# A change to a kernel

A Trainium2 kernel in raw Bass. Each change is traced through the code before it is run; then its result is given, and at the end why.

## The inputs

From the reference program:

~~~python
D_MODEL = 1024
BATCH = 1
SEQ = 1024
DEPTH = 1
HEAD_DIM = 64
BLOCK = 128
NEG_INF = -1e30
A_HEADS = 8
A_KV_HEADS = 2
A_WINDOW = 128
B_HEADS = 8
B_PATTERNS = ((128, 1), (512, 4), (2048, 16))
C_HEADS = 8
IDX_HEADS = 4
IDX_DIM = 64
TOPK_MAX = 256
D_HEADS = 8
N_BRANCH = 4
BRANCH_WIDTH = 8 * HEAD_DIM
N_ALIBI_HEADS = A_HEADS + B_HEADS + C_HEADS
D_FF = 2816
CONV_WIDTH = 3
LN_EPS = 1e-5
DEEPNORM_ALPHA = (2 * DEPTH) ** 0.25
DEEPNORM_BETA = (8 * DEPTH) ** -0.25
IN_SPLIT_SIZES = (
    A_HEADS * HEAD_DIM, A_KV_HEADS * HEAD_DIM, A_KV_HEADS * HEAD_DIM,
    B_HEADS * HEAD_DIM, B_HEADS * HEAD_DIM, B_HEADS * HEAD_DIM,
    C_HEADS * HEAD_DIM, HEAD_DIM, HEAD_DIM, IDX_HEADS * IDX_DIM, IDX_DIM, IDX_HEADS,
    D_HEADS * HEAD_DIM, D_HEADS * HEAD_DIM, D_HEADS * HEAD_DIM, D_HEADS,
)
IN_WIDTH = sum(IN_SPLIT_SIZES)
kernel_name = "hybrid_gated_parallel_mixer_deepnorm"
_drawn_inputs = setup_inputs
def setup_inputs(seed: int = 0) -> dict:
    key = jax.random.key(seed)
    ks = jax.random.split(key, 17)
    nrm = lambda k, shape, scale: jax.random.normal(k, shape, jnp.float32) * scale
    return {
        "x": nrm(ks[0], (BATCH, SEQ, D_MODEL), 1.0),
        "w_in": nrm(ks[1], (DEPTH, D_MODEL, IN_WIDTH), D_MODEL ** -0.5),
        "b_forget": jnp.linspace(1.0, 6.0, D_HEADS, dtype=jnp.float32)[None] + nrm(ks[2], (DEPTH, D_HEADS), 0.1),
        "sinks": nrm(ks[3], (DEPTH, A_HEADS), 0.5),
        "w_branch": nrm(ks[4], (DEPTH, N_BRANCH, BRANCH_WIDTH, D_MODEL), BRANCH_WIDTH ** -0.5),
        "w_gate": nrm(ks[5], (DEPTH, D_MODEL, N_BRANCH * D_MODEL), D_MODEL ** -0.5),
        "b_gate": nrm(ks[6], (DEPTH, N_BRANCH * D_MODEL), 0.1),
        "w_out": nrm(ks[7], (DEPTH, D_MODEL, D_MODEL), DEEPNORM_BETA * D_MODEL ** -0.5),
        "ln1_g": 1.0 + nrm(ks[8], (DEPTH, D_MODEL), 0.02),
        "ln1_b": nrm(ks[9], (DEPTH, D_MODEL), 0.02),
        "w_up": nrm(ks[10], (DEPTH, D_MODEL, D_FF), D_MODEL ** -0.5),
        "w_ffn_gate": nrm(ks[11], (DEPTH, D_MODEL, D_FF), D_MODEL ** -0.5),
        "conv_w": nrm(ks[12], (DEPTH, CONV_WIDTH, D_FF), CONV_WIDTH ** -0.5),
        "conv_b": nrm(ks[13], (DEPTH, D_FF), 0.02),
        "w_down": nrm(ks[14], (DEPTH, D_FF, D_MODEL), DEEPNORM_BETA * D_FF ** -0.5),
        "ln2_g": 1.0 + nrm(ks[15], (DEPTH, D_MODEL), 0.02),
        "ln2_b": nrm(ks[16], (DEPTH, D_MODEL), 0.02),
    }
def setup_inputs(seed=0):
    import zlib
    import numpy as np
    out = dict(_drawn_inputs(seed))
    spreads = {}
    factors = {'sinks': 6.62,
     'b_gate': 7.101,
     'ln1_g': 2.854,
     'ln1_b': 2.708,
     'conv_b': 8.0,
     'ln2_g': 2.863,
     'ln2_b': 2.858}
    for name, (base, spread) in spreads.items():
        noise = np.random.default_rng([zlib.crc32(name.encode()), seed]).standard_normal(out[name].shape)
        drawn = base * np.exp(spread * noise) if base else spread * noise
        out[name] = jnp.asarray(drawn.astype(out[name].dtype))
    for name, factor in factors.items():
        out[name] = (out[name] * factor).astype(out[name].dtype)
    return out
~~~

## The kernel

This version passes the check below. Parts that the changes do not touch are left out, as marked.

~~~python
import math
from contextlib import ExitStack
import numpy as np
import concourse.bass as bass
from concourse import mybir
F32 = mybir.dt.float32
F32R = mybir.dt.float32r
BF16 = mybir.dt.bfloat16
U32 = mybir.dt.uint32
U8 = mybir.dt.uint8
ALU = mybir.AluOpType
ACT = mybir.ActivationFunctionType
P = 128
D_MODEL = 1024
SEQ = 1024
NTOK = SEQ // P
NKT = D_MODEL // P
HALF = 512
HD = 64
# ... lines 20 to 28 left out
A, B, C, D = range(4)
# ... lines 30 to 41 left out
SC_COLS = 0
for _i in range(FIRST_TOPK, NTOK):
    SC_OFF[_i] = SC_COLS
# ... lines 45 to 51 stand in the diff
    def __init__(self):
        self.n = 0
    def next(self, k=1):
        self.n += k
        return self.n
def units_of(branch, pr):
    out = []
    for e in range(2):
        for i in range(NTOK):
            k0 = max(i - 1, 0) if branch == A else 0
# ... lines 62 to 68 stand in the diff
        if br == A:
            out += [("k", A, 0), ("v", A, 0)]
        if br == B:
            out += [("lncount",)]
        for pr in range(HEADS // 2):
# ... lines 74 to 80 left out
def pieces(n, size=HALF):
    return [(s, min(size, n - s)) for s in range(0, n, size)]
def build_layer(nc, x, w_in, b_forget, sinks, w_branch, w_gate, b_gate, w_out, ln1_g, ln1_b,
                w_up, w_ffn_gate, conv_w, conv_b, w_down, ln2_g, ln2_b, out):
    STEPS = steps()
    ctx = ExitStack()
    def sem(name):
        return ctx.enter_context(nc.semaphore(name))
    def sb(name, shape, dt=F32, scope=ctx):
        return scope.enter_context(nc.sbuf_tensor(name, shape, dt))
    with ctx:
        act_hi = sb("act_hi", [P, NKT, SEQ], F32R)
        act_lo = sb("act_lo", [P, NKT, SEQ], F32R)
# ... lines 94 to 97 left out
        ident = sb("ident", [P, P])
        gate_bias = sb("gate_bias", [P, 4 * NKT])
        convw = sb("convw", [P, NCONV, NFF])
        convb = sb("convb", [P, NFF])
        stat = sb("stat", [P, 64])
        mixer = ExitStack()
# ... lines 104 to 116 stand in the diff
        iw_t = sb("iw_t", [P, NTOK, IDX_HEADS], F32, mixer)
# ... lines 118 to 124 stand in the diff
        conv_s = sb("conv_s", [P, SEQ], F32, ffn)
        gelu_s = sb("gelu_s", [P, SEQ], F32, ffn)
        ffn.close()
# ... lines 128 to 131 left out
        obank2 = ctx.enter_context(nc.psum_tensor("obank2", [P, 1024], F32))
        chunk = [chunk2[:, 0:HALF], chunk2[:, HALF:1024]]
        obank = [obank2[:, 0:HALF], obank2[:, HALF:1024]]
# ... lines 135 to 142 left out
        pair_full = sem("pair_full")
        pair_free = sem("pair_free")
        chunk_full = sem("chunk_full")
        chunk_free = sem("chunk_free")
        obank_full = sem("obank_full")
        obank_free = sem("obank_free")
        act_part = sem("act_part")
        vec_step = sem("vec_step")
# ... lines 151 to 161 left out
        xres_loaded = [sem(f"xres_loaded{k}") for k in range(2)]
        split_done = sem("split_done")
        ln_loaded = sem("ln_loaded")
# ... lines 165 to 170 stand in the diff
            "p (t c) -> p t c", c=P)
        o_hi, o_lo = heads[:, 0:4, :], heads[:, 4:8, :]
        tile_released = []
        def w_tile(src, c0, cols, kt=NKT):
            return src.rearrange("(k p) c -> p k c", p=P)[:, 0:kt, c0:c0 + cols]
        def ring_sources(step):
# ... lines 177 to 189 left out
            if kind == "merge":
                br, res = step[1], []
# ... lines 192 to 210 left out
        def _(pe):
            ring, pairs, chunks, obanks, pvs = Tally(), Tally(), Tally(), Tally(), Tally()
            splits, probs = Tally(), Tally()
            def next_pair():
                u = pairs.next() - 1
                if u >= 2:
                    pe.wait_ge(pair_free, u - 1)
                return pair[u % 2]
            def next_chunk():
                u = chunks.next() - 1
                if u >= 2:
                    pe.wait_ge(chunk_free, u - 1)
                return chunk[u % 2]
            def weights(kt, cols):
                g = ring.next() - 1
                pe.wait_ge(hi_ready, g + 1)
# ... lines 227 to 232 stand in the diff
                    for k in range(kt):
# ... lines 234 to 239 stand in the diff
                for c in range(2):
                    t = next_chunk()
                    for j in range(4):
                        last = nc.tensor.transpose(t[:, j * P:(j + 1) * P],
                                                   src[:, (4 * c + j) * P:(4 * c + j + 1) * P], ident[:])
                    last.then_inc(chunk_full, 1)
            def stacked_scores(q, k_hi, k_lo, n, mask_at=None):
                dst = next_pair()
                for s, m in pieces(n):
                    masked = mask_at is not None and s <= mask_at < s + m
                    nc.tensor.matmul(dst[:, s:s + m], q, k_hi[:, s:s + m], start=True, stop=False)
                    last = nc.tensor.matmul(dst[:, s:s + m], q, k_lo[:, s:s + m], start=False, stop=not masked)
                    if masked:
# ... lines 253 to 259 stand in the diff
                    kv = {A: h // 4, C: 0}.get(br, e)
                    stacked_scores(heads[:, e, i * P:(i + 1) * P],
                                   heads[:, 2 + 2 * kv, k0 * P:k0 * P + n], heads[:, 3 + 2 * kv, k0 * P:k0 * P + n],
                                   n, i * P if br == D else None)
                def transposes(u):
                    n = units[u][4]
                    pe.wait_ge(prob_ready, probs.next())
                    for s, m in pieces(n):
# ... lines 268 to 274 stand in the diff
                    kv = {A: h // 4, C: 0}.get(br, e)
                    if i % 4 == 0:
                        o = obanks.next() - 1
                        if o >= 2:
                            pe.wait_ge(obank_free, o - 1)
                    dst = obank[(obanks.n - 1) % 2][:, (i % 4) * P:(i % 4 + 1) * P]
                    nkb = n // P
                    for s, m in pieces(n):
                        c = pvs.next() - 1
                        pe.wait_ge(chunk_free, chunk_base[u] + s // HALF + 1)
                        for j in range(m // P):
                            kb = s // P + j
                            v = v_view1[:, k0 + kb, :] if br == C else v_view[:, k0 + kb, kv, :]
                            for w, part in enumerate((pt_hi, pt_lo)):
                                last = nc.tensor.matmul(dst, v, part[:, c % PT_SLOTS, j * P:(j + 1) * P],
                                                        start=(kb == 0 and w == 0),
                                                        stop=(kb == nkb - 1 and w == 1))
                        if s + m < n or i % 4 != 3:
# ... lines 293 to 315 stand in the diff
                        if t % 2 == 0:
                            pe.wait_ge(x_loaded[t // 2], 16)
                        for c in range(2):
                            dst = next_chunk()
                            for j in range(4):
                                k = 4 * c + j
                                last = nc.tensor.transpose(dst[:, j * P:(j + 1) * P],
                                                           mid[:, t, k * P:(k + 1) * P], ident[:])
# ... lines 324 to 336 stand in the diff
                    for i in range(FIRST_TOPK, NTOK):
                        for h in range(IDX_HEADS):
# ... lines 339 to 350 stand in the diff
                elif kind == "outproj":
                    for dt in range(NKT):
                        project(act_hi, act_lo)
                        if dt >= 1:
                            pe.wait_ge(pair_free, pairs.n - 1)
                            transpose_tokens(prob[:, (dt - 1) % 2, :])
                    pe.wait_ge(pair_free, pairs.n)
                    transpose_tokens(prob[:, (NKT - 1) % 2, :])
                elif kind == "ln1":
                    for t in range(NTOK):
                        pe.wait_ge(split_done, splits.next())
                        for c in range(2):
                            dst = next_chunk()
                            for j in range(4):
                                k = 4 * c + j
                                last = nc.tensor.transpose(dst[:, j * P:(j + 1) * P],
                                                           mid[:, t, k * P:(k + 1) * P], ident[:])
                            last.then_inc(chunk_full, 1)
                    pe.wait_ge(chunk_free, chunks.n)
# ... lines 370 to 448 left out
        def _(act):
            ring, pairs, chunks, obanks, pts, mine = Tally(), Tally(), Tally(), Tally(), Tally(), Tally()
            vparts = Tally()
            def split_weights(n=1):
                for _ in range(n):
                    g = ring.next() - 1
                    kt, cols = ring_list[g]
# ... lines 456 to 461 left out
            def ahead():
                if ring.n < len(ring_list):
                    split_weights()
            def pair_in():
                u = pairs.next() - 1
                act.wait_ge(pair_full, u + 1)
                return pair[u % 2]
            def chunk_in():
                c = chunks.next() - 1
                act.wait_ge(chunk_full, c + 1)
                return chunk[c % 2]
            def part(dst, src, func=ACT.Copy, **kw):
                nc.scalar.activation(dst, src, func, **kw).then_inc(act_part, 1)
            def attention(br, pr):
                units = units_of(br, pr)
# ... lines 477 to 483 stand in the diff
                        last = nc.scalar.activation(stat[:, 8 + u % 4:9 + u % 4], sink[:, h:h + 1], ACT.Exp,
                                                    bias=stat[:, u % 4:u % 4 + 1])
                    last.then_inc(exp_done, 1)
                def pt(u):
                    h, e, i, k0, n = units[u]
                    for s, m in pieces(n):
                        t = chunk_in()
                        c = pts.next() - 1
                        if c >= PT_SLOTS:
                            what, value = pt_released[c - PT_SLOTS]
                            act.wait_ge({"pv": pv_used, "bank": obank_full}[what], value)
                        part(pt_hi[:, c % PT_SLOTS, 0:m], t[:, 0:m])
                def outputs(u):
                    if units[u][2] % 4 != 3:
                        return
                    o = obanks.next() - 1
# ... lines 500 to 515 stand in the diff
                kind = step[0]
                if kind == "x":
# ... lines 518 to 535 left out
                elif kind in ("ik", "kv_c"):
# ... lines 537 to 539 left out
                    if kind == "kv_c":
                        for c in range(2):
                            t = chunk_in().rearrange("p (t c) -> p t c", c=P)
                            part(v_view1[:, 4 * c:4 * c + 4, 0:HD], t[:, :, HD:P])
                    else:
                        chunks.next(2)
# ... lines 546 to 554 stand in the diff
                    rows = slice(HD, HD + HEADS)
                    act.wait_ge(vec_part, vparts.next())
                    nc.scalar.activation(prob[rows, 0, :], prob[rows, 0, :], ACT.Exp, scale=-1.0
# ... lines 558 to 561 left out
                elif kind == "scores":
                    act.wait_ge(c_ready, 1)
                    act.dma_start(c_dram, prob[HD:HD + HEADS, 0, :]).then_inc(c_stored, 16)
                    n_s = 0
                    for i in range(FIRST_TOPK, NTOK):
                        n = (i + 1) * P
                        for h in range(IDX_HEADS):
# ... lines 569 to 571 left out
                            else:
                                act.wait_ge(pair_free, pairs.n - 2)
# ... lines 574 to 577 left out
                elif kind == "osplit":
                    for k in range(4):
                        act.wait_ge(obank_free, obanks.n)
                        part(o_hi[:, k, :], o_t[:, k, :])
# ... lines 582 to 592 stand in the diff
                    for k in range(NKT):
                        act.wait_ge(pair_free, pairs.n)
                        part(act_hi[:, k, :], mid[:, k, :])
                elif kind == "outproj":
                    act.wait_ge(split_done, len(BRANCH_ORDER) + 1)
                    act.dma_start(ln1_gb[:, 0, :], ln1_g[0].partition_broadcast(P)).then_inc(ln_loaded, 16)
                    act.dma_start(ln1_gb[:, 1, :], ln1_b[0].partition_broadcast(P)).then_inc(ln_loaded, 16)
                    for dt in range(NKT):
                        if dt >= 2:
                            act.wait_ge(chunk_free, chunks.n - 2)
# ... lines 603 to 618 left out
                            x1_hi(t - 1)
                    x1_hi(NTOK - 1)
# ... lines 621 to 631 stand in the diff
                        ahead()
                elif kind == "down":
                    for half in range(2):
                        for k in range(NFF):
# ... lines 636 to 638 left out
                            else:
                                act.wait_ge(pair_free, pairs.n)
# ... lines 641 to 651 left out
        def _(pool):
# ... lines 653 to 657 left out
            def split_weights(n=1):
                for _ in range(n):
                    g = ring.next() - 1
                    kt, cols = ring_list[g]
# ... lines 662 to 682 left out
            nc.gpsimd.tensor_scalar(sink_neg[:], sink[:], -1.0, None, ALU.mult).then_inc(consts_ready, 1)
            for step in STEPS:
# ... lines 685 to 691 stand in the diff
                    split_weights(len(ring_sources(step)))
        @block.vector
        def _(dve):
            pairs, chunks, obanks, parts, own_steps = Tally(), Tally(), Tally(), Tally(), Tally()
            pts, exps_done, cb = Tally(), Tally(), Tally()
            def own(ins):
                ins.then_inc(vec_step, 1)
                dve.wait_ge(vec_step, own_steps.next())
            def pair_in():
                u = pairs.next() - 1
                dve.wait_ge(pair_full, u + 1)
                return pair[u % 2]
            def chunk_in():
                c = chunks.next() - 1
                dve.wait_ge(chunk_full, c + 1)
                return chunk[c % 2]
            def act_wrote():
                dve.wait_ge(act_part, parts.next())
            def topk_search():
                flip, low, cand, hit = (stat[:, 24 + 8 * k:24 + 8 * k + NSC].bitcast(U32) for k in range(4))
                count = stat[:, 56:56 + NSC]
                def count_at_least(limit):
                    for i in range(FIRST_TOPK, NTOK):
# ... lines 715 to 734 stand in the diff
            def topk_distances():
                limit = stat[:, 40:40 + NSC]
                above = stat[:, 56:56 + NSC]
                need = stat[:, 24:24 + NSC]
# ... lines 739 to 745 stand in the diff
                                                ALU.mult, ALU.add))
                    own(nc.vector.tensor_scalar(equal, s, limit[:, b:b + 1], None, ALU.is_equal))
                    own(nc.vector.tensor_tensor_scan(rank, equal, equal, 0.0, ALU.add, ALU.bypass))
                    own(nc.vector.scalar_tensor_tensor(equal, rank, need[:, b:b + 1], equal, ALU.is_le, ALU.mult))
# ... lines 750 to 755 stand in the diff
                own(nc.vector.tensor_copy(di, mid[:, 3, :]))
                own(nc.vector.tensor_scalar(count, dist[:], 128.0, None, ALU.is_le))
# ... lines 758 to 768 left out
            def attention(br, pr):
                units = units_of(br, pr)
                def biased(u):
                    h, e, i, k0, n = units[u]
                    if i == 0:
                        dve.wait_ge(pair_free, pairs.n)
                        if br == B:
                            own(nc.vector.scalar_tensor_tensor(bias[:], dist[:], SLOPES[B][h], mid[:, 1, :],
                                                               ALU.mult, ALU.add))
                        elif br == A:
                            own(nc.vector.tensor_scalar(bias[:, 0:2 * P], dist_a[:], SLOPES[A][h], None, ALU.mult))
                        elif br == D:
                            dve.wait_ge(c_bias[h % 2], 16 * (h // 2 + 1))
                    scale = 1.0
                    if br == B:
                        add = bias[:, DIST0 - i * P:SEQ]
                    elif br == A:
                        add = bias[:, 2 * P - n:2 * P]
                    elif br == D:
                        add = (bias, dist)[h % 2][:, 0:n]
                    else:
# ... lines 790 to 799 stand in the diff
                        dve.wait_ge(pair_free, pairs.n)
                        nc.vector.memset(stat[:, 63:64], 0.0).then_inc(bias_used, 1)
                def inverse(u):
                    h = units[u][0]
                    dve.wait_ge(exp_done, exps_done.next())
                    if br == A:
                        own(nc.vector.tensor_tensor(stat[:, 4 + u % 4:5 + u % 4], stat[:, 4 + u % 4:5 + u % 4],
                                                    stat[:, 8 + u % 4:9 + u % 4], ALU.add))
                    nc.vector.reciprocal(stat[:, 12 + u % 4:13 + u % 4], stat[:, 4 + u % 4:5 + u % 4]
                                         ).then_inc(rsum_ready, 1)
                def pt(u):
                    for s, m in pieces(units[u][4]):
                        t = chunk_in()
                        c = pts.next() - 1
                        act_wrote()
                        nc.vector.tensor_tensor(pt_lo[:, c % PT_SLOTS, 0:m], t[:, 0:m],
                                                pt_hi[:, c % PT_SLOTS, 0:m].bitcast(F32),
                                                ALU.subtract).then_inc(chunk_free, 1)
                def outputs(u):
                    h, e, i = units[u][0:3]
                    if i % 4 != 3:
                        return
# ... lines 822 to 844 stand in the diff
                return nc.vector.tensor_tensor(dst, src, hi.bitcast(F32), ALU.subtract)
            def layer_norm(t, g, b):
# ... lines 847 to 850 left out
                nc.vector.tensor_scalar(stat[:, 19:20], stat[:, 17:18], LN_EPS, None, ALU.add).then_inc(vec_part, 1)
                act_wrote()
                own(nc.vector.reciprocal(stat[:, 18:19], stat[:, 20:21]))
# ... lines 854 to 862 stand in the diff
                            src = chunk_in()
                            k = slice(4 * c, 4 * c + 4)
                            lo_part(act_lo[:, k, t * P:(t + 1) * P], src.rearrange("p (k t) -> p k t", k=4),
                                    act_hi[:, k, t * P:(t + 1) * P]).then_inc(chunk_free, 1)
                elif kind in ("q", "iq"):
                    if step == ("q", D, 0):
                        dve.wait_ge(pair_free, pairs.n)
# ... lines 870 to 872 left out
                    for e in range(2):
                        sc = SCALE if kind == "iq" else q_scale(step[1], 2 * step[2] + e)
                        act_wrote()
                        last = nc.vector.scalar_tensor_tensor(
                            heads[HD:P, slot + e, :], src[e * HD:(e + 1) * HD, :], sc,
                            heads[0:HD, slot + e, :].bitcast(F32), ALU.mult, ALU.subtract)
                    last.then_inc(pair_free, 1)
                elif kind == "k":
                    src = pair_in()
                    for e in range(2):
                        for r in range(2):
                            last = lo_part(heads[r * HD:(r + 1) * HD, 3 + 2 * e, :], src[e * HD:(e + 1) * HD, :],
                                           heads[r * HD:(r + 1) * HD, 2 + 2 * e, :], 2 * (1 - r))
                    last.then_inc(pair_free, 1)
                elif kind in ("ik", "kv_c"):
                    src = pair_in()
# ... lines 889 to 895 stand in the diff
                        if kind == "kv_c":
                            lo_part(v_view1[:, b, HD:P], t[:, :, HD:P], v_view1[:, b, 0:HD]).then_inc(chunk_free, 1)
                        else:
# ... lines 899 to 909 stand in the diff
                    z, az, ones = prob[rows, 1, :], prob[rows, 0, :], bias[rows, :]
                    nc.vector.tensor_scalar(z, src[rows, :], forget[rows, :], None, ALU.add).then_inc(pair_free, 1)
                    dve.wait_ge(pair_free, pairs.n)
# ... lines 913 to 916 left out
                    nc.vector.tensor_tensor_scan(az, ones, z, 0.0, ALU.mult, ALU.add).then_inc(c_ready, 1)
                elif kind == "scores":
                    for i in range(FIRST_TOPK, NTOK):
                        n = (i + 1) * P
                        s = score[:, SC_OFF[i]:SC_OFF[i] + n]
                        for h in range(IDX_HEADS):
# ... lines 923 to 928 left out
                            else:
                                ins = nc.vector.scalar_tensor_tensor(s, r, w, s, ALU.mult, ALU.add)
# ... lines 931 to 939 stand in the diff
                    attention(step[1], step[2])
                elif kind == "osplit":
                    for k in range(4):
                        last = lo_part(o_lo[:, k, :], o_t[:, k, :], o_hi[:, k, :])
                    last.then_inc(split_done, 1)
                elif kind == "merge":
# ... lines 946 to 951 stand in the diff
                            nc.vector.tensor_tensor(mid[:, dt, :], src[:, :], gate, ALU.mult).then_inc(pair_free, 2)
                        else:
                            own(nc.vector.tensor_tensor(gate, src[:, :], gate, ALU.mult))
                            nc.vector.tensor_tensor(mid[:, dt, :], mid[:, dt, :], gate, ALU.add
                                                    ).then_inc(pair_free, 2)
                elif kind == "msplit":
                    for k in range(NKT):
                        last = lo_part(act_lo[:, k, :], mid[:, k, :], act_hi[:, k, :])
                    last.then_inc(split_done, 1)
                elif kind == "outproj":
                    def residual(dt):
                        xr = (bias, dist)[dt % 2][:, :].rearrange("p (t c) -> p t c", c=P)
                        dve.wait_ge(xres_loaded[dt % 2], 16 * (dt // 2 + 1))
                        for c in range(2):
                            t = chunk_in().rearrange("p (t c) -> p t c", c=P)
                            b = slice(4 * c, 4 * c + 4)
                            nc.vector.scalar_tensor_tensor(mid[:, b, dt * P:(dt + 1) * P], xr[:, b, :], ALPHA, t,
                                                           ALU.mult, ALU.add).then_inc(chunk_free, 1)
                    for dt in range(NKT):
                        src = pair_in()
                        nc.vector.tensor_copy(prob[:, dt % 2, :], src[:, :]).then_inc(pair_free, 1)
# ... lines 973 to 1031 left out
    for step in steps():
# ... lines 1033 to 1045 left out
def kernel(**inputs):
# ... lines 1047 to 1050 left out
    for name in _INS:
        a = np.ascontiguousarray(inputs[name])
        arrays[f"in_{name}"] = a
        args.append(nc.dram_tensor(f"in_{name}", a.shape, mybir.dt.from_np(a.dtype), kind="ExternalInput").ap())
    args.append(nc.dram_tensor("layer_out", (1, SEQ, D_MODEL), F32, kind="ExternalOutput").ap())
# ... lines 1056 to 1058 left out
~~~

## The check

Each version is built for the chip and then run in the instruction-level simulator with its race detector on. The run must end, and the outputs must be finite and agree with the reference within bounds. A version can fail by a data race, a semaphore race, a deadlock, NaN or inf, wrong values, a read of memory that it has not written, or a refusal by the build. The simulator fills memory that was never written with NaN and refuses most reads of bytes that still belong to an earlier tile. The race detector takes semaphore waits and drains, with what follows from them, as order. Queue order serves between TensorE's matmuls and transposes, except in the row-tile case below; on another engine it does not order a compute instruction's write after an earlier compute instruction's read, whatever the distance. It also counts as data races, when nothing orders them, two engines on one PSUM bank and 32-partition quadrant, reads included; two matmuls from different row tiles of one tiling mode into one bank and quadrant; and two Pool instructions in which different Q7 cores both read or both write the same 16 partitions, the cores being counted from each operand's start partition. A wait on an engine's compute instruction covers its earlier compute instructions. Most reads of SBUF or PSUM bytes last written under another tensor's name are refused, padding included.

## Change 1, to the kernel above

~~~diff
--- before.py
+++ after.py
@@ -45,7 +45,9 @@
     SC_COLS += (_i + 1) * P
 NSC = NTOK - FIRST_TOPK
 PT_SLOTS = 3
-BRANCH_ORDER = (B, C, A, D)
+PROB_SLOTS = 3
+TOPK_PARTS = 8
+BRANCH_ORDER = (B, A, C, D)
 def q_scale(branch, h):
     return -SCALE / SLOPES[C][h] if branch == C else -SCALE
 class Tally:
@@ -62,7 +64,7 @@
             out.append((2 * pr + e, e, i, k0, (i + 1 - k0) * P))
     return out
 def steps():
-    out = [("x",), ("iq", 0), ("iq", 1), ("ik",), ("f",), ("scores",), ("topk",)]
+    out = [("x",), ("iq", 0), ("iq", 1), ("ik",), ("f",), ("scores",)]
     for nb, br in enumerate(BRANCH_ORDER):
         if br == C:
             out += [("kv_c",)]
@@ -104,13 +106,13 @@
         heads = sb("heads", [P, 8, SEQ], F32R, mixer)
         o_t = sb("o_t", [P, 4, SEQ], F32, mixer)
         score = sb("score", [P, SC_COLS], F32, mixer)
-        prob = sb("prob", [P, 2, SEQ], F32, mixer)
+        prob = sb("prob", [P, PROB_SLOTS, SEQ], F32, mixer)
         pt_hi = sb("pt_hi", [P, PT_SLOTS, HALF], F32R, mixer)
         pt_lo = sb("pt_lo", [P, PT_SLOTS, HALF], F32R, mixer)
         bias = sb("bias", [P, SEQ], F32, mixer)
         dist = sb("dist", [P, SEQ], F32, mixer)
         dist_a = sb("dist_a", [P, 2 * P], F32, mixer)
-        o_top = sb("o_top", [HD, HALF], F32, mixer)
+        o_top = sb("o_top", [P, HALF], F32, mixer)
         ident_b = sb("ident_b", [P, P], BF16, mixer)
         causal_b = sb("causal_b", [P, P], BF16, mixer)
         causal_neg = sb("causal_neg", [P, P], F32, mixer)
@@ -118,7 +120,6 @@
         forget = sb("forget", [P, 1], F32, mixer)
         sink = sb("sink", [P, HEADS], F32, mixer)
         sink_neg = sb("sink_neg", [P, HEADS], F32, mixer)
-        count_junk = sb("count_junk", [P, 2, SEQ], U8, mixer)
         mixer.close()
         ffn = ExitStack()
         h_t = sb("h_t", [P, NFF, SEQ], F32, ffn)
@@ -165,6 +166,7 @@
         out_ready = sem("out_ready")
         out_stored = sem("out_stored")
         block = ctx.enter_context(nc.Block())
+        count_junk = o_top[:, :].bitcast(U8).rearrange("p (s x) -> p s x", s=2)
         v_view = heads[:, 6:8, :].rearrange("p s x -> p (s x)").rearrange(
             "p (t h c) -> p t h c", h=2, c=P)
         v_view1 = heads[:, 6:8, :].rearrange("p s x -> p (s x)")[:, 0:NTOK * P].rearrange(
@@ -227,6 +229,9 @@
                 pe.wait_ge(lo_ready, g + 1)
                 return ring_view(w_hi, g, kt, cols), ring_view(w_lo, g, kt, cols)
             def project(x_hi, x_lo, kt=NKT, cols=P):
+                for _ in project_parts(x_hi, x_lo, kt, cols):
+                    pass
+            def project_parts(x_hi, x_lo, kt=NKT, cols=P):
                 hi, lo = weights(kt, cols)
                 dst = next_pair()
                 for s in range(0, SEQ, HALF):
@@ -234,6 +239,8 @@
                         for n, (w, a) in enumerate(((hi, x_hi), (hi, x_lo), (lo, x_hi))):
                             last = nc.tensor.matmul(dst[0:cols, s:s + HALF], w[:, k, :], a[:, k, s:s + HALF],
                                                     start=(k == 0 and n == 0), stop=(k == kt - 1 and n == 2))
+                        if k % 2 == 1 and (s == 0 or k < kt - 1):
+                            yield
                 last.then_inc(pair_full, 1)
                 tile_released.append((pair_full, pairs.n))
             def transpose_tokens(src):
@@ -253,7 +260,7 @@
                         last = nc.tensor.matmul(dst[:, mask_at:mask_at + P], ident_b[:], causal_b[:],
                                                 start=False, stop=True)
                 last.then_inc(pair_full, 1)
-            def attention(br, pr):
+            def attention(br, pr, filler):
                 units = units_of(br, pr)
                 def scores(u):
                     h, e, i, k0, n = units[u]
@@ -268,7 +275,7 @@
                         t = next_chunk()
                         for j in range(m // P):
                             last = nc.tensor.transpose(t[:, j * P:(j + 1) * P],
-                                                       prob[:, u % 2, s + j * P:s + (j + 1) * P], ident[:])
+                                                       prob[:, u % PROB_SLOTS, s + j * P:s + (j + 1) * P], ident[:])
                         last.then_inc(chunk_full, 1)
                 def values(u):
                     h, e, i, k0, n = units[u]
@@ -293,23 +300,48 @@
                             last.then_inc(pv_used, 1)
                         else:
                             last.then_inc(obank_full, 1)
+                def fill(parts):
+                    for _ in range(parts):
+                        next(filler, None)
+                pe.wait_ge(pair_free, pairs.n - (br in (B, D)))
+                scores(0)
+                if br in (B, D):
+                    pe.wait_ge(pair_free, pairs.n - 1)
+                    transpose_tokens(prob[:, PROB_SLOTS - 1, :])
                 chunk_base, at = [], chunks.n
                 for u in units:
                     chunk_base.append(at)
                     at += len(pieces(u[4]))
-                pe.wait_ge(pair_free, pairs.n)
-                pe.wait_ge(chunk_free, chunks.n)
-                scores(0)
                 scores(1)
-                for u in range(len(units)):
-                    transposes(u)
-                    if u + 2 < len(units):
+                n_units = len(units)
+                for u in range(n_units + 2):
+                    if u + 2 < n_units:
                         scores(u + 2)
-                    if u >= 1:
-                        values(u - 1)
-                values(len(units) - 1)
+                    draining = u >= n_units - 2
+                    if u == 2:
+                        pe.wait_ge(chunk_free, chunk_base[0])
+                    if u >= 2:
+                        values(u - 2)
+                    fill(2 * draining)
+                    if 1 <= u <= n_units:
+                        transposes(u - 1)
+                    fill(2 * draining)
+                for _ in filler:
+                    pass
+            def filler_of(at):
+                nxt = STEPS[at + 1]
+                if nxt[0] == "q":
+                    yield from project_parts(act_hi, act_lo)
+                    early.add(at + 1)
+                    if STEPS[at + 2][0] == "k":
+                        yield from project_parts(act_hi, act_lo)
+                        early.add(at + 2)
+                else:
+                    yield from project_parts(act_hi, act_lo)
+                    early.add(at + 2)
+            early = set()
             pe.wait_ge(consts_ready, 1)
-            for step in STEPS:
+            for at, step in enumerate(STEPS):
                 kind = step[0]
                 if kind == "x":
                     for t in range(NTOK):
@@ -324,13 +356,15 @@
                             last.then_inc(chunk_full, 1)
                     pe.wait_ge(chunk_free, chunks.n)
                 elif kind in ("iq", "q", "k"):
-                    project(act_hi, act_lo)
+                    if at not in early:
+                        project(act_hi, act_lo)
                 elif kind == "f":
                     project(act_hi, act_lo, cols=HD + HEADS)
                 elif kind in ("v", "ik", "kv_c"):
                     project(act_hi, act_lo)
-                    pe.wait_ge(pair_free, pairs.n)
-                    transpose_tokens(prob[:, 0, :])
+                    if kind != "v" or step[1] == A:
+                        pe.wait_ge(pair_free, pairs.n)
+                        transpose_tokens(prob[:, PROB_SLOTS - 1, :])
                 elif kind == "scores":
                     pe.wait_ge(chunk_free, chunks.n)
                     pe.wait_ge(pair_free, pairs.n)
@@ -339,12 +373,13 @@
                             stacked_scores(heads[:, (0, 1, 4, 5)[h], i * P:(i + 1) * P],
                                            heads[:, 2, :], heads[:, 3, :], (i + 1) * P)
                 elif kind == "attn":
-                    attention(step[1], step[2])
-                elif kind == "osplit":
-                    pe.wait_ge(split_done, splits.next())
+                    attention(step[1], step[2], filler_of(at))
                 elif kind == "merge":
-                    for _dt in range(NKT):
-                        project(act_hi, act_lo)
+                    for dt in range(NKT):
+                        if dt >= 1:
+                            project(act_hi, act_lo)
+                        if dt == 0:
+                            pe.wait_ge(split_done, splits.next())
                         project(o_hi, o_lo, kt=4)
                 elif kind == "msplit":
                     pe.wait_ge(split_done, splits.next())
@@ -477,7 +512,7 @@
                 def exps(u):
                     h, e, i, k0, n = units[u]
                     act.wait_ge(pair_free, pairs.next())
-                    last = nc.scalar.activation(prob[:, u % 2, 0:n], prob[:, u % 2, 0:n], ACT.Exp,
+                    last = nc.scalar.activation(prob[:, u % PROB_SLOTS, 0:n], prob[:, u % PROB_SLOTS, 0:n], ACT.Exp,
                                                 bias=stat[:, u % 4:u % 4 + 1], scale=-1.0,
                                                 accum_out=stat[:, 4 + u % 4:5 + u % 4])
                     if br == A:
@@ -500,16 +535,22 @@
                     act.wait_ge(obank_full, o + 1)
                     if o >= 1:
                         act.wait_ge(obank_free, o)
-                    part(o_top[:, :], obank[o % 2][0:HD, :])
-                for u in range(len(units)):
-                    exps(u)
-                    if u >= 1:
-                        pt(u - 1)
+                    part(o_top[0:HD, :], obank[o % 2][0:HD, :])
+                if br in (B, D):
+                    exps(0)
+                    v_hi()
+                for u in range(1 if br in (B, D) else 0, len(units) + 2):
+                    if u < len(units):
+                        exps(u)
                     if u >= 2:
-                        outputs(u - 2)
-                pt(len(units) - 1)
-                outputs(len(units) - 2)
+                        pt(u - 2)
+                    if u >= 3:
+                        outputs(u - 3)
                 outputs(len(units) - 1)
+            def v_hi():
+                for c in range(2):
+                    t = chunk_in().rearrange("p (t h c) -> p t h c", h=2, c=HD)
+                    part(v_view[:, 4 * c:4 * c + 4, :, 0:HD], t)
             pt_released = released_chunks()
             split_weights(2)
             for step in STEPS:
@@ -546,9 +587,9 @@
                     ahead()
                 elif kind == "v":
                     pairs.next()
-                    for c in range(2):
-                        t = chunk_in().rearrange("p (t h c) -> p t h c", h=2, c=HD)
-                        part(v_view[:, 4 * c:4 * c + 4, :, 0:HD], t)
+                    if step[1] == A:
+                        v_hi()
+                    act.wait_ge(pair_full, pairs.n)
                     ahead()
                 elif kind == "f":
                     pairs.next()
@@ -582,11 +623,11 @@
                 elif kind == "merge":
                     for dt in range(NKT):
                         src = pair_in()
+                        ahead()
                         if dt >= 2:
                             act.wait_ge(pair_free, pairs.n - 3)
                         part(prob[:, dt % 2, :], src[:, :], ACT.Sigmoid,
                              bias=gate_bias[:, step[1] * NKT + dt:step[1] * NKT + dt + 1])
-                        ahead()
                         pairs.next()
                         ahead()
                 elif kind == "msplit":
@@ -621,11 +662,11 @@
                 elif kind == "up":
                     for ft in range(NFF):
                         src = pair_in()
+                        ahead()
                         if ft >= 1:
                             act.wait_ge(pair_free, pairs.n - 1)
                         part(conv_s[:, :], src[:, :], ACT.Identity, scale=convw[:, 2, ft:ft + 1],
                              bias=convb[:, ft:ft + 1])
-                        ahead()
                         act.wait_ge(vec_part, vparts.next())
                         part(gelu_s[:, :], conv_s[:, :], ACT.Gelu_apprx_tanh)
                         pairs.next()
@@ -685,7 +726,7 @@
                 if step[0] == "attn":
                     for u, (h, e, i, k0, n) in enumerate(units_of(step[1], step[2])):
                         pool.wait_ge(rsum_ready, probs.next())
-                        nc.gpsimd.tensor_scalar(prob[:, u % 2, 0:n], prob[:, u % 2, 0:n],
+                        nc.gpsimd.tensor_scalar(prob[:, u % PROB_SLOTS, 0:n], prob[:, u % PROB_SLOTS, 0:n],
                                                 stat[:, 12 + u % 4:13 + u % 4], 1.0,
                                                 ALU.mult, ALU.mult).then_inc(prob_ready, 1)
                 else:
@@ -715,20 +756,23 @@
                         s = score[:, SC_OFF[i]:SC_OFF[i] + (i + 1) * P]
                         b = i - FIRST_TOPK
                         if b >= 2:
-                            dve.wait_ge(vec_step, own_steps.n - 1)
+                            dve.wait_ge(vec_step, own_steps.n)
                         nc.vector.tensor_scalar(count_junk[:, b % 2, 0:(i + 1) * P], s,
                                                 limit if isinstance(limit, float) else limit[:, b:b + 1],
                                                 None, ALU.is_ge, ALU.add, accum_out=count[:, b:b + 1]
                                                 ).then_inc(vec_step, 1)
                         own_steps.next()
+                        if b < NSC - 1:
+                            yield
                     dve.wait_ge(vec_step, own_steps.n)
-                count_at_least(0.0)
+                yield from count_at_least(0.0)
                 own(nc.vector.tensor_scalar(flip, count, float(TOPK), None, ALU.is_lt))
                 own(nc.vector.tensor_scalar(flip, flip, 31, 31, ALU.logical_shift_left, ALU.arith_shift_right))
                 own(nc.vector.memset(low, 0))
                 for bit in range(30, -1, -1):
                     own(nc.vector.scalar_tensor_tensor(cand, low, 1 << bit, flip, ALU.bitwise_or, ALU.bitwise_xor))
-                    count_at_least(cand.bitcast(F32))
+                    yield
+                    yield from count_at_least(cand.bitcast(F32))
                     own(nc.vector.tensor_scalar(hit, count, float(TOPK), None, ALU.is_ge))
                     own(nc.vector.scalar_tensor_tensor(low, hit, bit, low, ALU.logical_shift_left, ALU.bitwise_or))
                 own(nc.vector.tensor_tensor(cand, low, flip, ALU.bitwise_xor))
@@ -739,7 +783,7 @@
                 for i in range(FIRST_TOPK, NTOK):
                     n, b = (i + 1) * P, i - FIRST_TOPK
                     s = score[:, SC_OFF[i]:SC_OFF[i] + n]
-                    equal, rank = prob[:, 0, 0:n], prob[:, 1, 0:n]
+                    equal, rank = prob[:, 1, 0:n], bias[:, 0:n]
                     own(nc.vector.tensor_scalar(count_junk[:, 0, 0:n], s, limit[:, b:b + 1], None, ALU.is_gt, ALU.add,
                                                 accum_out=above[:, b:b + 1]))
                     own(nc.vector.tensor_scalar(need[:, b:b + 1], above[:, b:b + 1], -1.0, float(TOPK),
@@ -750,6 +794,7 @@
                     own(nc.vector.scalar_tensor_tensor(equal, s, limit[:, b:b + 1], equal, ALU.is_gt, ALU.add))
                     own(nc.vector.tensor_scalar(equal, equal, -HUGE, HUGE, ALU.mult, ALU.add))
                     own(nc.vector.tensor_tensor(s, equal, dist[:, DIST0 - i * P:SEQ], ALU.add))
+                    yield
             def ln_counts():
                 count, tmp, di = mid[:, 0, :], mid[:, 1, :], mid[:, 2, :].bitcast(U32)
                 own(nc.vector.tensor_scalar(mid[:, 3, :], dist[:], 4096.0, None, ALU.min))
@@ -790,10 +835,11 @@
                         scale = SLOPES[C][h]
                         add = dist[:, DIST0 - i * P:SEQ] if i < FIRST_TOPK else score[:, SC_OFF[i]:SC_OFF[i] + n]
                     src = pair_in()
-                    if u >= 2:
-                        dve.wait_ge(chunk_full, chunk_base[u - 2] + len(pieces(units[u - 2][4])))
+                    if u >= PROB_SLOTS:
+                        w = u - PROB_SLOTS
+                        dve.wait_ge(chunk_full, chunk_base[w] + len(pieces(units[w][4])))
                     nc.vector.tensor_tensor_reduce(
-                        out=prob[:, u % 2, 0:n], in0=src[:, 0:n], in1=add, scale=scale,
+                        out=prob[:, u % PROB_SLOTS, 0:n], in0=src[:, 0:n], in1=add, scale=scale,
                         scalar=sink_neg[:, h:h + 1] if br == A else 3e38, op0=ALU.add, op1=ALU.min,
                         accum_out=stat[:, u % 4:u % 4 + 1]).then_inc(pair_free, 1)
                     if br == D and i == NTOK - 1:
@@ -822,23 +868,31 @@
                     o = obanks.next() - 1
                     act_wrote()
                     nc.vector.tensor_tensor(o_t[e * HD:(e + 1) * HD, pr, (i - 3) * P:(i + 1) * P],
-                                            obank[o % 2][HD:P, :], o_top[:, :], ALU.add).then_inc(obank_free, 1)
+                                            obank[o % 2][HD:P, :], o_top[0:HD, :], ALU.add).then_inc(obank_free, 1)
+                if br in (B, D):
+                    biased(0)
+                    v_lo()
                 chunk_base, at = [], chunks.n
                 for u in units:
                     chunk_base.append(at)
                     at += len(pieces(u[4]))
-                biased(0)
-                for u in range(len(units)):
+                if br not in (B, D):
+                    biased(0)
+                for u in range(len(units) + 2):
                     if u + 1 < len(units):
                         biased(u + 1)
-                    inverse(u)
-                    if u >= 1:
-                        pt(u - 1)
+                    if u < len(units):
+                        inverse(u)
                     if u >= 2:
-                        outputs(u - 2)
-                pt(len(units) - 1)
-                outputs(len(units) - 2)
+                        pt(u - 2)
+                    if u >= 3:
+                        outputs(u - 3)
                 outputs(len(units) - 1)
+            def v_lo():
+                for c in range(2):
+                    t = chunk_in().rearrange("p (t h c) -> p t h c", h=2, c=HD)
+                    b = slice(4 * c, 4 * c + 4)
+                    lo_part(v_view[:, b, :, HD:P], t, v_view[:, b, :, 0:HD]).then_inc(chunk_free, 1)
             def lo_part(dst, src, hi, waits=1):
                 for _ in range(waits):
                     act_wrote()
@@ -854,9 +908,21 @@
                 own(nc.vector.tensor_scalar(z, z, stat[:, 16:17], stat[:, 18:19], ALU.subtract, ALU.mult))
                 own(nc.vector.tensor_tensor(z, z, g, ALU.mult))
                 return nc.vector.tensor_tensor(z, z, b, ALU.add)
+            def topk_all():
+                yield from topk_search()
+                yield from topk_distances()
+            def topk_parts(parts):
+                for _ in range(parts):
+                    next(topk, None)
+            topk = topk_all()
             dve.wait_ge(consts_ready, 1)
             for step in STEPS:
                 kind = step[0]
+                if kind in ("q", "k", "v") and step[1] != D:
+                    topk_parts(TOPK_PARTS)
+                if kind == "kv_c":
+                    for _ in topk:
+                        pass
                 if kind == "x":
                     for t in range(NTOK):
                         for c in range(2):
@@ -889,7 +955,7 @@
                     for r in range(2):
                         lo_part(heads[r * HD:(r + 1) * HD, 3, :], src[0:HD, :],
                                 heads[r * HD:(r + 1) * HD, 2, :], 2 * (1 - r))
-                    nc.vector.tensor_copy(prob[:, 0, :], src[:, :]).then_inc(pair_free, 1)
+                    nc.vector.tensor_copy(prob[:, PROB_SLOTS - 1, :], src[:, :]).then_inc(pair_free, 1)
                     for c in range(2):
                         t = chunk_in().rearrange("p (t c) -> p t c", c=P)
                         b = slice(4 * c, 4 * c + 4)
@@ -899,11 +965,9 @@
                             nc.vector.tensor_copy(iw_t[:, b, :], t[:, :, HD:HD + IDX_HEADS]).then_inc(chunk_free, 1)
                 elif kind == "v":
                     src = pair_in()
-                    nc.vector.tensor_copy(prob[:, 0, :], src[:, :]).then_inc(pair_free, 1)
-                    for c in range(2):
-                        t = chunk_in().rearrange("p (t h c) -> p t h c", h=2, c=HD)
-                        b = slice(4 * c, 4 * c + 4)
-                        lo_part(v_view[:, b, :, HD:P], t, v_view[:, b, :, 0:HD]).then_inc(chunk_free, 1)
+                    nc.vector.tensor_copy(prob[:, PROB_SLOTS - 1, :], src[:, :]).then_inc(pair_free, 1)
+                    if step[1] == A:
+                        v_lo()
                 elif kind == "f":
                     src = pair_in()
                     rows = slice(HD, HD + HEADS)
@@ -931,9 +995,6 @@
                             ins.then_inc(pair_free, 1)
                             dve.wait_ge(pair_free, pairs.n)
                         own(nc.vector.tensor_tensor(s[:, n - P:n], s[:, n - P:n], causal_neg[:], ALU.add))
-                elif kind == "topk":
-                    topk_search()
-                    topk_distances()
                 elif kind == "lncount":
                     ln_counts()
                 elif kind == "attn":
@@ -946,6 +1007,7 @@
                     for dt in range(NKT):
                         gate = prob[:, dt % 2, :]
                         pairs.next()
+                        topk_parts(TOPK_PARTS)
                         act_wrote()
                         src = pair_in()
                         if step[2]:
~~~

### Trace

1. Hunks in order.
- Constants: `PROB_SLOTS = 3`, `TOPK_PARTS = 8`, order becomes B, A, C, D.
- `steps()` loses `("topk",)`.
- `prob` gains a slot; `o_top` becomes [P, HALF]; tensor `count_junk` goes.
- `count_junk` becomes a U8 view of `o_top`.
- `project` becomes the generator `project_parts`.
- PE `attention`: filler, V transposes moved inside for B and D, deeper pipeline, `pair_free` and `chunk_free` waits moved.
- PE steps: early projections, `split_done` wait moved into merge.
- ScalarE: slot `u % 3`, `v_hi`, `o_top[0:HD]`, `ahead()` moved earlier in merge and up.
- Pool: slot `u % 3`.
- VectorE: top-k as generator, wait `vec_step >= own_steps.n`, scratch `prob[:, 1]` and `bias`, `v_lo`, V copy into `prob[:, 2]`, `topk_parts` in q, k, v and merge.

2. Space. `prob` adds 4096 bytes per partition and `count_junk` removes 2048. `o_top` occupies 2048 bytes per partition either way. Net growth is 2048 bytes; several allocations are left out, so the total cannot be formed. The view gives 2048 U8 split into two rows of 1024, which fits `0:(i + 1) * P` up to 1024.

3. `count_junk` aliases `o_top`. ScalarE writes `part(o_top[0:HD, :], obank[o % 2][0:HD, :])` after `obank_full >= o + 1`. VectorE writes `count_junk` in `topk_parts` at q, k, v and merge steps. Is a count ordered after the previous VectorE read of `o_top` in `outputs`?

4. Run ("attn", B, 0) to its end on VectorE. The last instruction is `outputs(15)`: `tensor_tensor(o_t[...], obank[...], o_top[0:HD, :], ALU.add).then_inc(obank_free, 1)`. It reads all 2048 bytes of `o_top` on partitions 0 to 63. No VectorE wait on `obank_free` is printed. The next step with kind q, k or v calls `topk_parts(8)` before any other wait. The order within a pair is left out (lines 74 to 80), but `filler_of` tests `nxt[0] == "q"` after attn, so q follows attn directly for pr 0 to 2.

5. Where does the generator resume? `FIRST_TOPK` is left out; `TOPK_MAX = 256` and the eight-wide stat slots suggest NSC = 6. `count_at_least(0.0)` then yields 5 times, and each bit yields 1 + 5 = 6 times. B pair 0 has q, k, v: 24 parts. Yields 1 to 5 belong to the first count; 6 to 11 to bit 30; 12 to 17 to bit 29; 18 to 23 to bit 28; yield 24 is the one after `own(... cand ...)` for bit 27. So the resumption at ("q", B, 1) starts with count b = 0, where `if b >= 2` is false and no wait is issued. It writes `count_junk[:, 0, 0:384]`, bytes 0 to 383 of `o_top` on all 128 partitions.

6. That write follows the read of step 4 on the same queue with no semaphore between them. The last `vec_step` wait was on the `cand` instruction, or on an `own` in `biased` at `i == 0`, both earlier than `outputs(15)`. A resumption at b >= 2 would be no better: `dve.wait_ge(vec_step, own_steps.n)` covers only instructions up to the last `vec_step` increment, which precedes `outputs(15)`. A resumption at b = 5 or b = 1 also writes first. With the yields placed as printed, every resumption begins with a count write, since each yield sits just before a count. The value of NSC therefore does not matter. The check's rule is that queue order on VectorE does not order a write after an earlier read. The Trainium skill, "VectorE: DVE Perf Modes", likewise says that the per-op drain is no data-visibility fence. This is a write-after-read race on `o_top`.

7. The opposite direction: count writes against ScalarE's later `o_top` write. ScalarE waits `obank_full`, which follows `chunk_free` from VectorE's `pt`, issued after the counts, and a wait on a later instruction covers earlier ones. ScalarE's earlier write of `o_top` is covered by `act_wrote()` in `outputs`. Both close.

8. Is anything met before that point? Counts at ("q", B, 0), k and v: between successive counts into the same row, b and b+2 have the wait; b = 0 of the next bit follows `own`. `count[:, b]` is read after the final `wait_ge(vec_step, own_steps.n)`. `score` is written in "scores" ending in `own(...)`. The stat columns 24 to 61 are apart from attention's 0 to 15 and 63. `ln_counts` uses `mid` and `dist` only in the printed lines.

9. PE entry for B, with p = `pairs.n` after v. `pe.wait_ge(pair_free, p - 1)` covers q and k splits. `scores(0)` takes pair p+1, waiting `pair_free >= p - 1`. Then `pairs.n - 1 = p` covers the V copy into `prob[:, 2]` before `transpose_tokens`. ScalarE runs `exps(0)` after `pair_free >= p + 1`, then `v_hi`; VectorE runs `biased(0)`, then `v_lo`. No cycle. `values(0)` waits `chunk_free >= chunk_base[0]` at u = 2, covering `v_lo`.

10. Slot reuse. `biased(2)` writes `prob[:, 2]`, last read by the V transposes; `v_lo` waited `chunk_full` for both chunks first. `biased(3)` writes slot 0 after `chunk_full >= chunk_base[0] + 1`, from `transposes(0)` at PE trip u = 1, which needs `inverse(0)` from VectorE trip 0. Satisfied.

11. Cycle test at PE trip 2: `scores(4)` needs `biased(2)` (VectorE trip 1). `values(0)` needs `pt(0)` at VectorE trip 2, after `biased(3)`, which needs `scores(3)` from PE trip 1, and `inverse(2)`, which needs `exps(2)`. ScalarE does `exps(2)` before `pt(0)`. All producers come earlier. At trip 8, `values(6)` uses two pieces and `transposes(7)` then needs the chunks freed by `pt(6)`, already waited. `stat` column `u % 4`: `biased(u + 1)` overwrites the column of unit u − 3, whose `exp_done` was waited at `inverse`.

12. Filler. At u = 14, `scores` has finished at u = 13, so `next_pair` keeps the tally order q, k after the units. The q pair waits for `biased(14)`, at VectorE trip 13. The k pair waits for `biased(15)` and writes the other buffer. Eight parts per projection and 16 fills match. `weights` waits `hi_ready` and `lo_ready`; the ring waits are left out, so a deadlock there is neither shown nor excluded.

13. Remaining places. `topk_distances` writes `prob[:, 1]` and `bias`; it comes about 190 parts in, long after step 6. In merge, `act.wait_ge(pair_free, pairs.n - 3)` stays before the sigmoid. The moved `split_done` wait still precedes `project(o_hi, o_lo, kt=4)`. These all lie after ("q", B, 1).

14. Weighing. The write of `count_junk` after the read of `o_top` at ("q", B, 1) lacks any wait on every schedule and comes after the first attention call, whose waits closed in steps 9 to 12. A ring deadlock from the early weights is only possible and rests on unseen lines. The forecast is a data race on `o_top`.

Verdict before the run: it fails with a data race (chance of passing: 7 in 100).

### Result

The version failed with a data race.

~~~text
RaceCondition: Single-core race (core 0)
WRITE(o_top) without proper synchronization with prior op READ(o_top) which is DVE instruction #202, but this WRITE is only synchronized with DVE instructions through #201.
Prior Instruction I-18869 : DVE TensorTensor wait:S[act_part]>=83 out=[dt.float32@o_t_set+262656:[[4096, 64], [1, 512]]] in=[dt.float32@obank2_set+66048:[[1024, 64], [1, 512]], dt.float32@o_top_set:[[512, 64], [1, 512]]] op=AluOpType.add  update:S[obank_free]++1
Current Instruction I-18870 : DVE TensorScalarPtr out=[dt.uint8@o_top_set:[[2048, 128], [1, 384]], dt.float32@stat_set+56:[[64, 128], [1, 1]]] in=[dt.float32@score_set:[[4224, 128], [1, 384]], dt.float32@stat_set+40:[[64, 128], [1, 1]]] op0=AluOpType.is_ge reverse0=False op1=AluOpType.add reverse1=False apply_transpose=False is_tensor_scalar_addr=False is_scalar_tensor_tensor=False is_tensor_tensor_scan=False negate_second_output=False  update:S[vec_step]++1
~~~

## Trying a fix

Step 6 found it: I-18869 is `outputs(15)`, which reads `o_top` and increments `obank_free` as DVE #202. I-18870 is the count with b = 0, which writes `count_junk[:, 0, 0:384]` while synchronized only through #201. Every resumption of `topk_parts` needs a wait on that `obank_free` increment.

~~~diff
--- before.py
+++ after.py
@@ -913,4 +913,5 @@
                 yield from topk_distances()
             def topk_parts(parts):
+                dve.wait_ge(obank_free, obanks.n)
                 for _ in range(parts):
                     next(topk, None)
~~~

`obanks.n` counts the VectorE `outputs` reads already issued, so the wait orders each resumed count after all of them and cannot deadlock. The drain at `kv_c` likely follows merge waits with no `outputs` between. The first use of `prob[:, 1]` and `bias` as scratch, during A, is ordered by `chunk_full` and `exp_done`. No space is added. The main remaining risk is a hidden fault in the later pipeline or the unprinted weight ring, so passing is likely but not certain. Chance of passing: 76 in 100.

The patched version passed the check.

The run confirms the cause and the patch; it was not run on a chip. `dve.wait_ge(obank_free, obanks.n)` is a real ordering and cures the race. "Every resumption" in the cause is too wide: the calls at k and v have no `outputs` between them and an earlier call of `topk_parts`, and those in merge come after `osplit`, where ScalarE waits for `obank_free` before each `part` that VectorE waits for, so there the wait adds nothing. It gives up only the overlap of a count with the last add. The same wait at the end of `outputs` would also serve.

## Why change 1 failed

The deciding rule is the check's, and the message applies it: VectorE queue order does not order a write after an earlier read. In the kernel before the change `count_junk` was its own tensor, so the two never shared bytes.

Likely only the checker objects (not run). The Trainium skill, "VectorE: DVE Perf Modes", models an instruction as held until earlier ones finish when its output starts in another quadrant than the last SBUF output, here 0 against 2. No vendor document backs that model.

The trace in hindsight. Two details are off, without effect on the verdict. In step 6, the last `yield` of `topk_distances` has no count after it. In step 12, each projection yields seven times, so the end of q and the start of k share one call and 15 calls, not 16, use up both. Steps 4 to 6 decided it.

Step 5 guessed NSC = 6 from `TOPK_MAX` and the stat slots, because the line that sets `FIRST_TOPK` is left out. The message confirms it: the `score` row of 4224 = 128 × 33 and the width 384 give `FIRST_TOPK` = 2. Steps 4, 5 and 9 assumed the left-out q, k, v order.

The drain warning cited in step 6 was measured for read-after-write, so the finding rests on the check's rule alone.

The patched version keeps the allocations and early projections, which settles the space doubt of step 2 and the ring deadlock doubt of step 12 for the build and simulator.

To carry over. When a scratch buffer becomes a view of another tensor and its writer is interleaved as a generator, find the first write after each resumption. Check that a semaphore wait or a drain, or what follows from one, orders it after the last read of the aliased tensor, also when both run on one engine other than TensorE.
